# A change to a kernel

A Trainium2 kernel in raw Bass. Each change is traced through the code before it is run; then its result is given, and at the end why.

## The inputs

From the reference program:

~~~python
D_MODEL = 1024
BATCH = 1
SEQ = 256
DEPTH = 2
F32 = jnp.float32
EPS = 1e-6
MEM_LEN = 256
MAX_POS_OFFSET = 1024
SSM_WIDTH = 512
SSM_GROUP = 16
SSM_GROUPS = SSM_WIDTH // SSM_GROUP
SSM_STATE = 64
DT_MIN = 1e-3
DT_MAX = 1e-1
ATT_HEAD_DIM = 64
ATT_SLOTS = 4
DIL_PAIRS = ((128, 1), (512, 4), (2048, 16))
N_DIL = len(DIL_PAIRS)
ATT_HEADS = ATT_SLOTS * N_DIL
ATT_WIDTH = ATT_HEADS * ATT_HEAD_DIM
ATT_OUT = ATT_SLOTS * ATT_HEAD_DIM
BLOCK = 128
ROPE_THETA = 10000.0
X_HEADS = 4
X_HEAD_DIM = 128
X_WIDTH = X_HEADS * X_HEAD_DIM
N_BRANCH = 3
IN_COLS = SSM_WIDTH + 3 * ATT_WIDTH + X_WIDTH + N_BRANCH * D_MODEL
D_FF = 2816
N_EXPERTS = 8
TOP_K = 2
D_FF_EXPERT = 3584
N_DENSE = (DEPTH + 1) // 2
N_MOE = DEPTH // 2
kernel_name = 'hybrid_s5_dilated_memory_moe_block'
~~~

The reference program's inputs, by name, type and shape:

~~~text
x: float32 [1, 256, 1024]
mem: float32 [1, 256, 1024]
positions: int32 [1, 256]
norm_mix: float32 [2, 1024]
w_in: float32 [2, 1024, 6400]
ssm_a_re: float32 [2, 32, 64]
ssm_a_im: float32 [2, 32, 64]
ssm_log_dt: float32 [2, 32]
ssm_b_re: float32 [2, 32, 64, 16]
ssm_b_im: float32 [2, 32, 64, 16]
ssm_c_re: float32 [2, 32, 16, 64]
ssm_c_im: float32 [2, 32, 16, 64]
ssm_d: float32 [2, 512]
ssm_w_glu: float32 [2, 512, 1024]
w_ssm_out: float32 [2, 512, 1024]
att_q_norm: float32 [2, 64]
att_k_norm: float32 [2, 64]
w_att_out: float32 [2, 256, 1024]
norm_mem: float32 [2, 1024]
w_mem_kv: float32 [2, 1024, 1024]
mem_q_norm: float32 [2, 128]
mem_k_norm: float32 [2, 128]
w_mem_out: float32 [2, 512, 1024]
w_o: float32 [2, 1024, 1024]
norm_ffn: float32 [2, 1024]
ffn_w_gate: float32 [1, 1024, 2816]
ffn_w_up: float32 [1, 1024, 2816]
ffn_w_down: float32 [1, 2816, 1024]
moe_w_router: float32 [1, 1024, 8]
moe_w_gate: float32 [1, 8, 1024, 3584]
moe_w_up: float32 [1, 8, 1024, 3584]
moe_w_down: float32 [1, 8, 3584, 1024]
~~~

## The kernel

This version passes the check below. Parts that the changes do not touch are left out, as marked.

~~~python
import math
from contextlib import ExitStack
import numpy as np
import concourse.bass as bass
from concourse import mybir
F32 = mybir.dt.float32
F32R = mybir.dt.float32r
I32 = mybir.dt.int32
ALU = mybir.AluOpType
ACT = mybir.ActivationFunctionType
AX = mybir.AxisListType
P = 128
BANK = 512
# ... lines 14 to 21 left out
def decoder_trunk(nc, x_in, mem_in, positions, norm_mix, w_in, a_re, a_im, log_dt, b_re, b_im,
# ... lines 23 to 25 left out
    _, SEQ, D = x_in.shape
    MEM = mem_in.shape[1]
    L = norm_mix.shape[0]
    C = SEQ // P
    KD = D // P
    COLS = w_in.shape[2]
    GROUPS, STATE = a_re.shape[1:]
# ... lines 33 to 38 left out
    HD = g_q.shape[1]
    SLOTS = w_att_out.shape[1] // HD
    DIL = (1, 4, 16)
    SPAN = 128
    NG = len(DIL)
    HEADS = NG * SLOTS
    AW = HEADS * HD
# ... lines 46 to 50 left out
    NE = router.shape[2]
# ... lines 52 to 54 left out
    KT = TILE // BANK
# ... lines 56 to 60 left out
    NF = FF // 256
    FFN_TILES = 3 * NF
# ... lines 63 to 75 stand in the diff
    ctx = ExitStack()
    sems = {}
    def sem(name):
        if name not in sems:
            sems[name] = ctx.enter_context(nc.semaphore(name))
        return sems[name]
    def buffers(stack):
        return lambda name, shape, dt=F32: stack.enter_context(nc.sbuf_tensor(name, shape, dt))
    with ctx:
        sb = buffers(ctx)
        ps = ctx.enter_context(nc.psum_tensor("ps", [P, 8, BANK], F32))
        def renamed(name, shape, dt):
            with ExitStack() as place:
                return place.enter_context(nc.sbuf_tensor(name, shape, dt))
        sb("edge", [P, 224])
        x = sb("x", [P, C, D])
        end_halves = renamed("end_halves", [P, 2, BANK], F32R)
        end_hi, end_lo = end_halves[:, 0], end_halves[:, 1]
        h_hi = renamed("h_hi", [P, C, D], F32R)
# ... lines 95 to 109 stand in the diff
        ones = sb("ones", [P, P])
        before = sb("before", [P, P])
        ramp_i = sb("ramp_i", [P, SEQ], I32)
        ramp = sb("ramp", [P, SEQ])
# ... lines 114 to 116 left out
        gains = par[:, 0:3 * L * KD].rearrange("p (i l k) -> p i l k", i=3, l=L)
# ... lines 118 to 120 left out
        rs = sb("rs", [P, 4])
        half_neg = sb("half_neg", [P, 64])
        half_pi = sb("half_pi", [P, 1])
        mark = sb("mark", [P, 1])
# ... lines 125 to 132 stand in the diff
        mask = sb("mask", [P, NG * 3 * P])
# ... lines 134 to 143 left out
        soT_lo = renamed("soT_lo", [P, KS, SEQ], F32R)
        gT = mb("gT", [P, KS, SEQ])
# ... lines 146 to 152 stand in the diff
        cT = mb("cT", [P, NJ, 2, 2 * GCH])
        pos_i = mb("pos_i", [P, C], I32)
# ... lines 155 to 202 left out
        fb = buffers(ffn)
# ... lines 204 to 211 left out
        hT_hi = buffers(dense_only)("hT_hi", [P, KD, SEQ], F32R)
        hT_lo = buffers(dense_only)("hT_lo", [P, KD, SEQ], F32R)
        dense_only.close()
# ... lines 215 to 228 stand in the diff
        xe_lo = fb("xe_lo", [P, KD, P], F32R)
        y_rows = renamed("y_rows", [P, D], F32)
        y_hi = fb("y_hi", [P, D], F32R)
        y_part = renamed("y_part", [P, D], F32)
        y_lo = fb("y_lo", [P, D], F32R)
        disp_plain = renamed("disp_plain", [P, C, 2, P], F32)
        disp = fb("disp", [P, C, 2, P], F32R)
# ... lines 236 to 242 left out
        slot_of = fb("slot_of", [P, C, NE + 1])
# ... lines 244 to 251 left out
        slot_at = fb("slot_at", [P, C, NE])
        gate_at = fb("gate_at", [P, C, NE])
# ... lines 254 to 261 stand in the diff
            return pair if isinstance(pair, int) and pair < NE // 2 else pair - (NE // 2 - 1)
        def combines_before(e):
            return e - (NE - 1)
        def hidden_place(n):
# ... lines 266 to 275 stand in the diff
            return (3, 1)[n] if odd and group == 2 else (group + 2 * n) % 4
        SHORT_ROUNDS = tuple(tuple((odd, half, g) for half in range(2) for g in range(2)) for odd in range(2))
        DOWN_ROUNDS = (((0, 0, 0), (0, 0, 1), (0, 0, 2), (0, 1, 1)),
                       ((0, 1, 2), (1, 0, 1), (0, 1, 0), (1, 0, 2)),
# ... lines 280 to 295 stand in the diff
            return t.rearrange("p (b i j) -> p i b j", i=4, j=2 * GROUP)
# ... lines 297 to 301 left out
        def spread(a, axis, n):
            a = a.unsqueeze(axis)
            shape = list(a.shape)
            shape[axis] = n
            return a.to_broadcast(shape)
# ... lines 307 to 377 left out
        USES, MIDDLE = tile_uses()
# ... lines 379 to 385 left out
        def mixer_use(l, i):
            name, count = USES[i]
# ... lines 388 to 418 left out
        lparams = sem("layer_params_loaded")
# ... lines 420 to 426 stand in the diff
        EARLIER = [len(range(r, MIXED, R)) for r in range(R)] + [sum(n % R == r for n in PAIRS) for r in range(R)] + [0]
        EARLIER = [count + 1 for count in EARLIER]
# ... lines 429 to 445 left out
        def _(sp):
            def load(n, src, shift=0, blocks_=None, cols_=slice(None)):
                if n >= R:
# ... lines 449 to 451 left out
                    else:
                        name, count = USES[i]
# ... lines 454 to 471 left out
            for l in range(L):
# ... lines 473 to 475 left out
                if l == 0:
                    n0 = MIX_TILES
                    def load_pair(n, f, half, shift=0):
                        rows = slice(half * KT * P, (half + 1) * KT * P)
# ... lines 480 to 482 left out
                        sp.dma_start(v[:, :, 256:BANK], up).then_inc(up_full[n % R], 16)
# ... lines 484 to 495 left out
            sp.dma_start(rt[:], router[0].rearrange("(k p) e -> p k e", p=P)).then_inc(sem("router_loaded"), 16)
            sp.wait_ge(sem("slot_used"), L * (UNITS + 2))
            sp.wait_ge(sem("probsT_ready"), L * UNITS)
            experts_at = list(range(FIXED))
            def load_order():
                sp.wait_ge(sem("routed"), 1)
# ... lines 502 to 511 stand in the diff
                    sp.wait_ge(sem("mixer_hi_ready"), 2 * L * MIX_TILES)
                elif n == KD + RD - 2:
                    sp.wait_ge(sem("columns_done"), COL_TILES * L)
# ... lines 515 to 521 left out
                sp.dma_start(place, src).then_inc(arrived[0], 16)
            def load_down(n):
                if n >= RD:
                    sp.wait_ge(sem("down_tiles_used"), n - RD + 1)
                else:
                    sp.wait_ge(sem("hidden_tiles_used"), KD + (n - 2) % RD + 1)
# ... lines 528 to 533 left out
                sp.dma_start(ring_d[:, n % RD, :].rearrange("p (k n) -> p k n", n=D), src).then_inc(full_d[n % RD], 16)
# ... lines 535 to 590 left out
        def _(pool):
            built = sem("pool_chain")
            n = [0]
            def chain(ins):
                n[0] += 1
                ins.then_inc(built, 1)
                pool.wait_ge(built, n[0])
# ... lines 598 to 670 left out
            for c in range(C):
                for g in range(NG):
                    last = nc.gpsimd.affine_select(out=gmask(c, g), in_=gmask(c, g), compare_op=ALU.is_ge, fill=NEG,
                                                   base=c * P, pattern=[[-1, (c + 1) * P]], channel_multiplier=1)
# ... lines 675 to 686 left out
            for l in range(L):
# ... lines 688 to 722 left out
                rsqrt_mean(rs[:, 2:2 + C], ss[:, 2:2 + C], D, (sem("x_squared"), 2 * l + 2), sem("x_rs"))
                if l == 0:
                    load_matrices(nc.gpsimd, 1)
                    ssm_zeros(1)
                    second_input(1)
# ... lines 728 to 778 stand in the diff
            tr = [0]
# ... lines 780 to 806 left out
            def part(n, i, tiles, lhs, k_tile, width=BANK, between=None):
# ... lines 808 to 868 left out
                        pe.wait_ge(sem("memT_scaled"), 1)
# ... lines 870 to 1190 left out
            def experts():
# ... lines 1192 to 1215 left out
                nc.tensor.matmul(ps[:, 3, 2 * NE:3 * NE], ones_r[:], sel[:, 1, :], start=False,
# ... lines 1217 to 1224 stand in the diff
                            for c in range(C):
                                last = nc.tensor.matmul(o, part_[:, c, k * P:(k + 1) * P],
                                                        disp[:, c].rearrange("p i s -> p (i s)"),
                                                        start=i == 0 and c == 0, stop=i == 1 and c == C - 1,
                                                        skip_group_check=True)
                    last.then_inc(sem("gathered"), 1)
# ... lines 1231 to 1264 left out
                    last.then_inc(sem("split_used"), 1)
# ... lines 1266 to 1293 stand in the diff
                    e, own = h // 2, h // 2 % 2 * P
                    for k in range(KD):
                        n = hidden_tiles[0]
# ... lines 1297 to 1304 stand in the diff
                        for g in range(groups(e)):
                            for i in range(4):
                                last = nc.tensor.matmul(ps[GROUP * i:GROUP * (i + 1), banks + g, 0:BLOCK].rearrange(
# ... lines 1308 to 1310 left out
                                                        skip_group_check=True)
                        last.then_inc(sem("hidden_tiles_used"), 1)
                def gate_columns(h):
                    if h == 1:
                        pe.wait_ge(sem("gates_ready"), 1)
                    elif h > 1:
                        pe.wait_ge(sem("products_ready"), h)
# ... lines 1318 to 1322 left out
                def down_columns(h, part):
                    e = h // 2
                    pe.wait_ge(sem("aT_ready"), h + 1)
                    if h % 2 == 0 and part == 0 and e > 0:
                        pe.wait_ge(sem("y_taken"), e)
                    for i in ((0, 1, 2), (3, 4, 5, 6))[part]:
# ... lines 1329 to 1331 left out
                        pe.wait_ge(full_d[n % RD], 16 * (EARLIER[n % RD] + n // RD + 1))
                        w = ring_d[:, n % RD, :].rearrange("p (k n) -> p k n", n=D)
                        for round_ in down_rounds(e):
                            for q, (odd, half, g) in enumerate(round_):
                                only = g == 2
                                last = nc.tensor.matmul(ps[GROUP * q:GROUP * (q + 1), 4 + half, :],
# ... lines 1338 to 1340 left out
                                                        stop=end and (only or odd == 1), skip_group_check=True)
# ... lines 1342 to 1348 stand in the diff
                            last = nc.tensor.transpose(ps[:, 2, col:col + P], disp_plain[:, c, half, :], ident[:])
# ... lines 1350 to 1362 left out
                def first_pass():
# ... lines 1364 to 1374 stand in the diff
                            taken_transposes(*rows_at(h))
# ... lines 1376 to 1379 left out
                def expert(pair, odd, last_one):
# ... lines 1381 to 1391 left out
                    def step(f, shift, first, between=None, gathers=None):
# ... lines 1393 to 1395 left out
                        if gathers == 1:
                            pe.wait_ge(sem("xe_scaled"), 2 * gathers_before(pair + 1) + 1)
# ... lines 1398 to 1422 left out
                def first_gather():
# ... lines 1424 to 1440 stand in the diff
                    gate_first(2 * pair0 - NE)
# ... lines 1442 to 1458 left out
        def _(act):
# ... lines 1460 to 1889 left out
            def experts():
# ... lines 1891 to 1910 left out
                for c in range(C):
                    nc.scalar.activation(h_hi[:, c, :], x[:, c, :], ACT.Copy, scale=rs[:, 2 + c:3 + c]).then_inc(
                        sem("h_hi_ready"), 1)
# ... lines 1914 to 1917 left out
                def gathered_high(pair, odd, half):
                    k = slice(half * KT, (half + 1) * KT)
                    act.wait_ge(sem("xe_scaled"), 2 * gathers_before(pair) + 1 + half)
                    nc.scalar.activation(xe_hi[:, k], xe[:, k, odd * P:(odd + 1) * P], ACT.Copy).then_inc(
# ... lines 1922 to 1958 stand in the diff
                def expert(pair, odd, last_one):
# ... lines 1960 to 1968 left out
                    def act_hi(a, down_done, dst=aT_hi):
                        act.wait_ge(sem("actT_done"), a)
                        act.wait_ge(sem("split_used"), down_done)
                        nc.scalar.activation(dst[:, 0:BANK], ps[:, 2, :], ACT.Copy).then_inc(sem("aT_hi_ready"), 1)
# ... lines 1973 to 2003 left out
                def one_pass(pair0):
                    base = 2 * pair0 - NE
# ... lines 2006 to 2023 left out
        def _(dve):
# ... lines 2025 to 2027 left out
            def chain(ins):
                n[0] += 1
                ins.then_inc(done, 1)
                dve.wait_ge(done, n[0])
# ... lines 2032 to 2482 left out
                last.then_inc(sem("memT_scaled"), 1)
# ... lines 2484 to 2575 left out
            def gates_by_place():
# ... lines 2577 to 2579 left out
                for c in range(C):
                    chain(V.tensor_tensor(same, at_place[:], spread(gate[:, c, others], 1, SORTED), ALU.mult))
                    chain(V.tensor_reduce(gate_at[:, c, others], same, AX.X, ALU.add))
# ... lines 2583 to 2591 stand in the diff
                chain(V.tensor_reduce(rstat[:, 2:4], gate[:], AX.X, ALU.add))
# ... lines 2593 to 2605 stand in the diff
                    last.then_inc(sem("dispatch_ready"), 1)
                def scale_gathered(pair, half, bank=6):
                    k = slice(half * KT, (half + 1) * KT)
                    dve.wait_ge(sem("gathered"), 2 * gathers_before(pair) + 1 + half)
                    V.tensor_tensor(xe[:, k], ps[:, bank:bank + 2, :].rearrange("p b (k t) -> p (b k) t", t=2 * P),
                                    spread(gains[:, 2, 1, k], 2, 2 * P), ALU.mult).then_inc(sem("xe_scaled"), 1)
                def gathered_low(e, odd, half):
                    k = slice(half * KT, (half + 1) * KT)
                    dve.wait_ge(sem("xe_hi_ready"), 2 * e + 1 + half)
                    V.tensor_tensor(xe_lo[:, k], xe[:, k, odd * P:(odd + 1) * P], xe_hi[:, k].bitcast(F32),
                                    ALU.subtract).then_inc(sem("xe_ready"), 1)
# ... lines 2617 to 2627 left out
                def product(h):
                    dve.wait_ge(sem("hidden_tiles_used"), 2 * KD * (h + 1))
# ... lines 2630 to 2632 left out
                    for g in range(n):
                        up, gate_ = (t.rearrange("p (b j k) -> p b k j", j=GROUP, k=2)
                                     for t in (ps[:, bank + g, 0:BLOCK], gates[:, g]))
                        last = V.tensor_tensor(acts[:, g].rearrange("p (b k j) -> p b k j", k=2, j=GROUP), up, gate_,
# ... lines 2637 to 2652 stand in the diff
                        even, odd = (slice(GROUP * q, GROUP * (q + 1)) for q in (
# ... lines 2654 to 2659 left out
                        else:
                            for g in range(2):
                                q = down_quarter(1, g, 0)
# ... lines 2663 to 2682 stand in the diff
                            last = V.tensor_scalar(disp_plain[:, c, half, last_rows_of(half)], slot_ramp[:, 0:2 * GROUP],
                                                   slot_at[:, c, NE - 1:NE], None, ALU.is_equal)
                    last.then_inc(sem("dispatch_ready"), 1)
                def last_rows():
                    y = ps[:, 4:6, :].rearrange("p b n -> p (b n)")
                    for half, (high, low) in enumerate((("y_half_hi_ready", "y_half_ready"), ("y_hi_ready", "y_ready"))):
                        o = slice(half * BANK, (half + 1) * BANK)
# ... lines 2690 to 2720 stand in the diff
                    ci = combines_before(2 * pair + odd)
# ... lines 2722 to 2733 left out
                    if ahead_:
                        dve.wait_ge(sem("gathered"), 2 * gathers_before(pair) + 2)
# ... lines 2736 to 2768 left out
                def one_pass(pair0):
                    base = 2 * pair0 - NE
# ... lines 2771 to 2823 left out
~~~

## The check

Each version is built for the chip and then run in the instruction-level simulator with its race detector on. The run must end, and the outputs must be finite and agree with the reference within bounds. A version can fail by a data race, a semaphore race, a deadlock, NaN or inf, wrong values, a read of memory that it has not written, or a refusal by the build. The simulator fills memory that was never written with NaN and refuses most reads of bytes that still belong to an earlier tile. The race detector takes semaphore waits and drains, with what follows from them, as order. Queue order serves between TensorE's matmuls and transposes, except in the row-tile case below; on another engine it does not order a compute instruction's write after an earlier compute instruction's read, whatever the distance. It also counts as data races, when nothing orders them, two engines on one PSUM bank and 32-partition quadrant, reads included; two matmuls from different row tiles of one tiling mode into one bank and quadrant; and two Pool instructions in which different Q7 cores both read or both write the same 16 partitions, the cores being counted from each operand's start partition. A wait on an engine's compute instruction covers its earlier compute instructions. Most reads of SBUF or PSUM bytes last written under another tensor's name are refused, padding included.

## Change 1, to the kernel above

~~~diff
--- before.py
+++ after.py
@@ -63,13 +63,22 @@
     NFE = FE // BANK
     MOE_TILES = 6 * NFE
     CAP, GROUP = 3 * 32, 32
-    FIXED = 2
+    FIXED = 1
     SHORT = (FIXED, NE - 1)
     SORTED = NE - FIXED
     HALVES, BLOCK = 2 * NE, FE // 8
     WIDE = 4 * BLOCK
-    RH, RD = KD, 7
+    RH, RD = KD + 2, 7
     DOWN_TILES = FE // 2 // (2 * P)
+    HIDDEN = 2 * KD * HALVES - RD
+    PLACE = [m % RH for m in range(HIDDEN)]
+    ARRIVALS = [PLACE[:m + 1].count(PLACE[m]) for m in range(HIDDEN)]
+    PRIOR = [max((i for i in range(m) if PLACE[i] == PLACE[m]), default=None) for m in range(HIDDEN)]
+    def ring_index(n):
+        return n if n < KD else n - RD
+    def ring_tile(m):
+        return m if m < KD else m + RD
+    LANDED_USED = ring_tile(max(m for m in range(HIDDEN) if PLACE[m] < 3)) + 1
     assert BLOCK <= BANK and 2 * DOWN_TILES * 2 * P == FE and WIDE == 2 * DOWN_TILES * P
     assert COLS == IN_FULL * BANK + 256 and FF % 256 == 0 and FE % BANK == 0 and NF % 2 == 1
     assert FFN_TILES % H == 0 and MOE_TILES % RM == 0
@@ -95,15 +104,18 @@
         in_hi = renamed("in_hi", [P, KD, SEQ], F32R)
         h = sb("h", [P, C, D])
         xT_lo = renamed("xT_lo", [P, KD, SEQ], F32R)
+        with ExitStack() as idle_hidden:
+            buffers(idle_hidden)("hT_place", [P, WIDE])
+            gates = buffers(idle_hidden)("gates", [P, 3, BLOCK])
+            spare_place = buffers(idle_hidden)("spare_place", [P, WIDE])
         hT = sb("hT", [P, KD, SEQ])
-        normed = renamed("normed", [P, C, D], F32)
-        gates = renamed("gates", [P, 3, BLOCK], F32)
         xT_hi = sb("xT_hi", [P, KD, SEQ], F32R)
         ring_lo = renamed("ring_lo", [P, R, TILE], F32R)
         with ExitStack() as idle_ring:
             aT_last = buffers(idle_ring)("aT_last", [P, 2, BANK], F32R)
             h_lo = buffers(idle_ring)("h_lo", [P, C, D], F32R)
             xe = buffers(idle_ring)("xe", [P, KD, 2 * P])
+            taken = buffers(idle_ring)("taken", [P, D])
         last_hi, last_lo = aT_last[:, 0], aT_last[:, 1]
         ring = sb("ring", [P, R, TILE])
         ident = sb("ident", [P, P])
@@ -125,8 +137,7 @@
         rt = sb("rt", [P, KD, NE])
         sb("edge2", [P, 32])
         with ExitStack() as idle_memory:
-            gain_row = buffers(idle_memory)("gain_row", [P, D])
-            taken = buffers(idle_memory)("taken", [P, D])
+            memory_place = buffers(idle_memory)("memory_place", [P, WIDE])
         aT_end = renamed("aT_end", [P, 2 * DOWN_TILES, CAP], F32)
         memT = sb("memT", [P, KD, MEM])
         aT = renamed("aT", [P, 2 * DOWN_TILES, CAP], F32)
@@ -146,7 +157,7 @@
         last_ring = ExitStack()
         ring_e = buffers(last_ring)("ring_e", [P, RM - 1, TILE])
         last_ring.close()
-        ring_h = renamed("ring_h", [P, RH - 1, WIDE], F32)
+        ring_h = renamed("ring_h", [P, KD - 1, WIDE], F32)
         gT_hi = renamed("gT_hi", [P, KS, SEQ], F32R)
         bT = mb("bT", [P, NJ // 4, 2, P])
         gT_lo = renamed("gT_lo", [P, KS, SEQ], F32R)
@@ -215,14 +226,13 @@
         before_r = fb("before_r", [P, P], F32R)
         ones_r = fb("ones_r", [P, P], F32R)
         slot_ramp = fb("slot_ramp", [P, P])
-        routes = fb("routes", [P, C, NE, 4], F32R)
-        token_i = fb("token_i", [P, C], I32)
-        token = fb("token", [P, C])
-        spare_row = fb("spare_row", [P, 1])
-        slot_values = fb("slot_values", [P, 2, 2, 4])
-        row_of = fb("row_of", [P, 2])
-        row_i = fb("row_i", [P, 2, 2], I32)
-        slot_gate = fb("slot_gate", [P, 2, 2])
+        before_row = fb("before_row", [P, NE])
+        limit = fb("limit", [P, NE])
+        row_of = fb("row_of", [P, C, NE])
+        own_row = fb("own_row", [P, C, NE])
+        pick = fb("pick", [P, 2, C])
+        row_i = fb("row_i", [P, 2, C], I32)
+        weight = fb("weight", [P, 2, C])
         last_dispT = fb("last_dispT", [P, 2, C * P], F32R)
         acts = renamed("acts", [P, 3, BLOCK], F32)
         xe_hi = fb("xe_hi", [P, KD, P], F32R)
@@ -254,8 +264,14 @@
         spill = fb("spill", [P, NE])
         ffn.close()
         TURNS = MOE_TILES // RM
-        sums = nc.dram_tensor("sums", [SEQ + P, D], F32).ap()
-        rows = nc.dram_tensor("rows", [SEQ + P, D], F32).ap()
+        def groups(e):
+            return 2 if e in SHORT else 3
+        def slots(e):
+            return GROUP * groups(e)
+        def first_row(e):
+            return 1 + sum(slots(i) for i in range(e))
+        slot_rows = nc.dram_tensor("slot_rows", [first_row(NE - 1), D], F32).ap()
+        landed = ring_h[:].rearrange("p r n -> p (r n)")[:, 0:2 * C * D].rearrange("p (i c d) -> p i c d", c=C, d=D)
         def by_rows(t):
             return t.rearrange("(c p) d -> p c d", p=P)
         def gathers_before(pair):
@@ -266,10 +282,12 @@
             if KD <= n < KD + RD:
                 r = (n - KD + 2) % RD
                 return ring_d[:, r, 0:WIDE], (full_d[r], 16 * EARLIER[r])
-            m = n if n < KD else n - RD
-            return hidden_tile(m % RH), (full_h[m % RH], 16 * (m // RH + 1))
+            m = ring_index(n)
+            return hidden_tile(PLACE[m]), (full_h[PLACE[m]], 16 * ARRIVALS[m])
         def hidden_tile(k):
-            return ring_h[:, k, :] if k < RH - 1 else hT[:].rearrange("p k t -> p (k t)")[:, 0:WIDE]
+            if k >= KD:
+                return (spare_place[:], memory_place[:])[k - KD]
+            return ring_h[:, k, :] if k < KD - 1 else hT[:].rearrange("p k t -> p (k t)")[:, 0:WIDE]
         def down_rounds(e):
             return DOWN_ROUNDS if groups(e) == 3 else SHORT_ROUNDS
         def down_quarter(n, group, odd):
@@ -280,16 +298,14 @@
                        ((1, 0, 0), (1, 1, 2), (1, 1, 0), (1, 1, 1)))
         def taken_blocks(part):
             return range(part * KT, (part + 1) * KT)
-        def groups(e):
-            return 2 if e in SHORT else 3
-        def slots(e):
-            return GROUP * groups(e)
         def last_rows_of(half):
             return slice(2 * GROUP * half, 2 * GROUP * (half + 1))
         def rows_at(h):
             return (h // 2 + 1, h % 2) if 2 <= h < HALVES - 2 else None
-        def slots_at(h):
-            return 0 if h == 1 else h // 4 + 1 if h % 4 == 2 and h < HALVES - 2 else None
+        def gathered_at(h):
+            if h == 1:
+                return FIXED
+            return h // 2 + 1 if h % 2 == 0 and 2 <= h < HALVES - 2 else None
         def activations(h):
             return aT if h < HALVES - 1 else aT_end
         def by_quarters(t):
@@ -420,7 +436,7 @@
         N_SMALL = 7
         BASE = [0, MIX_TILES + FFN_TILES]
         full_h = [sem(f"expert_tile_arrived_{r}") for r in range(RH)]
-        FIRST_PASS = [len(range(r, 2 * KD * HALVES - RD, RH)) for r in range(RH)]
+        FIRST_PASS = [PLACE.count(r) for r in range(RH)]
         full_d = [*full, *up_full, sem("last_place_arrived")]
         MIXED = BASE[1] + MIX_TILES
         PAIRS = [MIX_TILES + i for i in range(4)] + [MIX_TILES + 3 * f - 1 + i for f in range(2, NF) for i in range(2)]
@@ -502,10 +518,10 @@
                 for i in range(SORTED):
                     experts_at.append(sp.value_load(order_i[0:1, i:i + 1], min_val=0, max_val=NE - 1))
             def load_hidden(n):
-                if n >= KD + RD:
-                    before_ = n - RD - RH
-                    sp.wait_ge(sem("hidden_tiles_used"), before_ + 1 + (0 if before_ < KD else RD))
-                elif n == RH - 1:
+                in_ring = not KD <= n < KD + RD
+                if in_ring and PRIOR[ring_index(n)] is not None:
+                    sp.wait_ge(sem("hidden_tiles_used"), ring_tile(PRIOR[ring_index(n)]) + 1)
+                elif n == KD - 1:
                     sp.wait_ge(sem("logits_done"), 1)
                 elif n == KD:
                     sp.wait_ge(sem("merged_ready"), 2 * L)
@@ -728,51 +744,21 @@
                     second_output(1)
                     rotary_gains(1)
             def expert_rows():
-                pool.wait_ge(sem("memT_scaled"), 1)
-                pool.dma_start(gain_row[:], norm_ffn[1:2, :].to_broadcast([P, D])).then_inc(sem("gain_row_loaded"), 16)
-                pool.wait_ge(sem("h_ready"), C)
-                pool.wait_ge(sem("h_hi_ready"), C)
-                chain(nc.gpsimd.iota(token_i[:], pattern=[[P, C]], base=0, channel_multiplier=1))
-                chain(nc.gpsimd.tensor_copy(token[:], token_i[:]))
-                nc.gpsimd.tensor_scalar(spare_row[:], token[:, 0:1], float(SEQ), None, ALU.add)
-                nc.gpsimd.tensor_copy(routes[:, :, :, 0], spread(token[:], 2, NE))
-                nc.gpsimd.tensor_copy(routes[:, :, :, 1], ones[:, 0:C * NE].rearrange("p (c e) -> p c e", c=C)).then_inc(
-                    sem("route_rows_ready"), 1)
-                pool.dma_start(by_rows(sums[0:SEQ]), x[:]).then_inc(sem("rows_stored"), 16)
-                pool.dma_start(sums[SEQ:SEQ + P], x[:, 0, :]).then_inc(sem("rows_stored"), 16)
-                def slot_indices(pair):
-                    pool.wait_ge(sem("slot_values_taken"), pair + 1)
-                    v = slot_values[:, pair % 2]
-                    chain(nc.gpsimd.tensor_scalar(row_of[:], v[:, :, 1], -1.0, 1.0, ALU.mult, ALU.add))
-                    chain(nc.gpsimd.tensor_tensor(row_of[:], row_of[:], spare_row[:].to_broadcast([P, 2]), ALU.mult))
-                    chain(nc.gpsimd.tensor_tensor(row_of[:], row_of[:], v[:, :, 0], ALU.add))
-                    if pair > 1:
-                        pool.wait_ge(sem("rows_added"), 16 * 2 * (pair - 1))
-                    chain(nc.gpsimd.tensor_copy(row_i[:, pair % 2], row_of[:]))
-                    nc.gpsimd.tensor_tensor(slot_gate[:, pair % 2], v[:, :, 2], v[:, :, 3], ALU.add).then_inc(
-                        sem("slots_ready"), 1)
-                def row_index(e):
-                    return bass.IndirectOffsetOnAxis(row_i[0:slots(e), e // 2 % 2, e % 2:e % 2 + 1], 0)
-                pool.wait_ge(sem("rows_normed"), 1)
-                pool.dma_start(by_rows(rows[0:SEQ]), normed[:]).then_inc(sem("rows_stored"), 16)
-                pool.dma_start(rows[SEQ:SEQ + P], normed[:, 0, :]).then_inc(sem("rows_stored"), 16)
-                slot_indices(0)
-                pool.wait_ge(sem("rows_stored"), 16 * 4)
-                for e in range(NE):
-                    if e % 2 == 1 and e < NE - 1:
-                        slot_indices(e // 2 + 1)
-                    if 1 <= e < NE - 1:
-                        if e > 1:
-                            pool.wait_ge(sem("rows_transposed"), 2 * (e - 1))
-                        pool.indirect_dma_start(taken[0:slots(e + 1)], None, rows, row_index(e + 1)).then_inc(sem("rows_taken"), 16)
-                    if e > 0:
-                        pool.wait_ge(sem("rows_ready"), e)
-                        if e > 1:
-                            pool.wait_ge(sem("rows_added"), 16 * (e - 1))
-                        pool.indirect_dma_start(sums, row_index(e - 1), y_rows[0:slots(e - 1)], None, compute_op=ALU.add).then_inc(
-                            sem("rows_added"), 16)
-                pool.wait_ge(sem("rows_added"), 16 * (NE - 1))
-                pool.dma_start(x[:], by_rows(sums[0:SEQ])).then_inc(sem("x_summed"), 16)
+                pool.wait_ge(sem("h_ready"), C + 1)
+                chain(nc.gpsimd.memset(y_part[0:1, :], 0.0))
+                pool.dma_start(slot_rows[0:1, :], y_part[0:1, :]).then_inc(sem("rows_stored"), 16)
+                for e in range(NE - 1):
+                    pool.wait_ge(sem("y_taken"), e + 1)
+                    pool.dma_start(slot_rows[first_row(e):first_row(e + 1), :], y_rows[0:slots(e)]).then_inc(
+                        sem("rows_stored"), 16)
+                pool.wait_ge(sem("token_rows_known"), 1)
+                pool.wait_ge(sem("rows_stored"), 16 * NE)
+                pool.wait_ge(sem("hidden_tiles_used"), LANDED_USED)
+                for i in range(2):
+                    for c in range(C):
+                        pool.indirect_dma_start(landed[:, i, c], None, slot_rows,
+                                                bass.IndirectOffsetOnAxis(row_i[:, i, c:c + 1], 0)).then_inc(
+                            sem("rows_landed"), 16)
             expert_rows()
         @block.tensor
         def _(pe):
@@ -1217,8 +1203,8 @@
                                  stop=True).then_inc(sem("places_done"), 1)
                 keep_busy(4)
                 def gather(pair, half, bank=6):
-                    pe.wait_ge(sem("dispatch_ready"), pair + 2)
-                    pe.wait_ge(sem("h_ready"), C)
+                    pe.wait_ge(sem("dispatch_ready"), pair + 3)
+                    pe.wait_ge(sem("h_ready"), C + 1)
                     for k in range(half * KT, (half + 1) * KT):
                         o = ps[:, bank + k % KT // 2, k % 2 * 2 * P:(k % 2 + 1) * 2 * P]
                         for i, part_ in enumerate((h_hi, h_lo)):
@@ -1266,28 +1252,28 @@
                 def gate_first(e):
                     pe.wait_ge(sem("silu_done"), NF + NFE * e)
                     hidden(0, FFN_TILES, MOE_TILES * e, e)
-                def slot_rows(pair):
-                    pe.wait_ge(sem("dispatch_ready"), pair + 1)
-                    if pair > 0:
-                        pe.wait_ge(sem("slot_values_taken"), pair)
-                    if pair == 0:
-                        pe.wait_ge(sem("routes_ready"), 1)
-                        pe.wait_ge(sem("route_rows_ready"), 1)
-                    for i in range(2):
-                        for c in range(C):
-                            last = nc.tensor.matmul(ps[:, 3, 4 * i:4 * i + 4], disp[:, c, i, :],
-                                                    routes[:, c, 2 * pair + i, :], start=c == 0, stop=c == C - 1,
-                                                    skip_group_check=True)
-                    last.then_inc(sem("slot_values_done"), 1)
-                def taken_transposes(e, part):
-                    pe.wait_ge(sem("rows_taken"), 16 * (e - 1))
-                    if e > 2:
-                        pe.wait_ge(sem("xe_taken"), 2 * (e - 3) + part + 1)
+                def gather_rows(e):
+                    pe.wait_ge(sem("dispatch_ready"), e // 2 + 2)
+                    if e == FIXED:
+                        pe.wait_ge(sem("products_ready"), 1)
+                    else:
+                        pe.wait_ge(sem("xe_taken"), 2 * (e - FIXED) + 1)
+                    for half in range(2):
+                        o = slice(half * BANK, (half + 1) * BANK)
+                        for i, part_ in enumerate((h_hi, h_lo)):
+                            for c in range(C):
+                                last = nc.tensor.matmul(ps[:, 6 + half, :], disp[:, c, e % 2, :], part_[:, c, o],
+                                                        start=i == 0 and c == 0, stop=i == 1 and c == C - 1)
+                    last.then_inc(sem("rows_gathered"), 1)
+                def row_transposes(e, part):
                     for i, k in enumerate(taken_blocks(part)):
                         last = nc.tensor.transpose(ps[:, 6 + part, i * CAP:i * CAP + slots(e)],
                                                    taken[0:slots(e), k * P:(k + 1) * P],
                                                    ident[0:slots(e), 0:slots(e)])
-                    last.then_inc(sem("rows_transposed"), 1)
+                    return last
+                def taken_transposes(e, part):
+                    pe.wait_ge(sem("rows_taken"), e - FIXED + 2)
+                    row_transposes(e, part).then_inc(sem("rows_transposed"), 1)
                 hidden_tiles = [0]
                 down_tiles = [0]
                 def columns_product(h, banks):
@@ -1297,8 +1283,8 @@
                         hidden_tiles[0] += 1
                         if h == 0 and k % KT == 0:
                             pe.wait_ge(sem("xe_scaled"), k // KT + 1)
-                        elif h > 2 and h % 2 == 0 and k % KT == 0:
-                            pe.wait_ge(sem("xe_taken"), 2 * (e - 2) + k // KT + 1)
+                        elif h >= 2 * FIXED and h % 2 == 0 and k % KT == 0:
+                            pe.wait_ge(sem("xe_taken"), 2 * (e - FIXED) + k // KT + 2)
                         place, arrived = hidden_place(n)
                         pe.wait_ge(*arrived)
                         w = by_quarters(place)
@@ -1342,7 +1328,7 @@
                         last.then_inc(sem("down_tiles_used"), 1)
                 def last_dispatch():
                     pe.wait_ge(sem("products_ready"), HALVES)
-                    pe.wait_ge(sem("dispatch_ready"), NE // 2 + 1)
+                    pe.wait_ge(sem("dispatch_ready"), NE // 2 + 2)
                     for half in range(2):
                         for c in range(C):
                             col = (half * C + c) * P
@@ -1364,11 +1350,14 @@
                     first_gather()
                     for h in range(HALVES):
                         gate_columns(h)
-                        if slots_at(h) is not None:
-                            slot_rows(slots_at(h))
+                        if gathered_at(h) is not None:
+                            gather_rows(gathered_at(h))
                         if h > 0:
                             down_columns(h - 1, 0)
                         up_columns(h)
+                        if h == 1:
+                            for part in range(2):
+                                taken_transposes(FIXED, part)
                         if h > 0:
                             down_columns(h - 1, 1)
                         if rows_at(h) is not None:
@@ -1424,17 +1413,17 @@
                     pe.wait_ge(sem("dispatch_ready"), 1)
                     pe.wait_ge(sem("h_hi_ready"), C)
                     for half in range(2):
+                        o = slice(half * BANK, (half + 1) * BANK)
                         for i, part_ in enumerate((h_hi, h_lo)):
                             for c in range(C):
-                                if i == 1 and half == 0:
-                                    pe.wait_ge(sem("h_ready"), c + 1)
-                                for k in range(half * KT, (half + 1) * KT):
-                                    o = ps[:, 6 - 2 * half + k % KT // 2, k % 2 * 2 * P:(k % 2 + 1) * 2 * P]
-                                    last = nc.tensor.matmul(o, part_[:, c, k * P:(k + 1) * P],
-                                                            disp[:, c].rearrange("p i s -> p (i s)"),
-                                                            start=i == 0 and c == 0 and k % 2 == 0,
-                                                            stop=i == 1 and c == C - 1, skip_group_check=True)
-                        last.then_inc(sem("gathered"), 1)
+                                if i == 1:
+                                    pe.wait_ge(sem("h_ready"), c + 1 + half * (c == C - 1))
+                                last = nc.tensor.matmul(ps[:, 6 + half, :], disp[:, c, 0, :], part_[:, c, o],
+                                                        start=i == 0 and c == 0, stop=i == 1 and c == C - 1)
+                        last.then_inc(sem("rows_gathered"), 1)
+                    for half in range(2):
+                        pe.wait_ge(sem(("rows_taken", "xe_taken")[half]), 1)
+                        row_transposes(0, half).then_inc(sem("gathered"), 1)
                 def one_pass(pair0):
                     gather(pair0, 0)
                     gather(pair0, 1, 4)
@@ -1922,37 +1911,35 @@
                         sem("xe_hi_ready"), 1)
                 def gate_silu(h):
                     act.wait_ge(sem("hidden_tiles_used"), 2 * KD * h + KD)
-                    if h == 0:
-                        act.wait_ge(sem("rows_stored"), 16 * 4)
-                    else:
+                    if h > 0:
                         act.wait_ge(sem("products_ready"), h)
                     n = groups(h // 2)
                     nc.scalar.activation(gates[:, 0:n], ps[:, 0:n, 0:BLOCK], ACT.Silu).then_inc(sem("gates_ready"), 1)
                 def take_rows(e, part):
-                    act.wait_ge(sem("rows_transposed"), 2 * (e - 2) + part + 1)
+                    act.wait_ge(sem("rows_transposed"), 2 * (e - FIXED) + part + 1)
                     own = e % 2 * P
-                    nc.scalar.activation(xe[:, part * KT:(part + 1) * KT, own:own + slots(e)],
-                                         ps[:, 6 + part, 0:KT * CAP].rearrange("p (k t) -> p k t", t=CAP)[:, :, 0:slots(e)],
-                                         ACT.Copy).then_inc(sem("xe_taken"), 1)
-                def take_slots(pair):
-                    act.wait_ge(sem("slot_values_done"), pair + 1)
-                    if pair > 1:
-                        act.wait_ge(sem("slots_ready"), pair - 1)
-                    nc.scalar.activation(slot_values[:, pair % 2].rearrange("p i v -> p (i v)"), ps[:, 3, 0:8],
-                                         ACT.Copy).then_inc(sem("slot_values_taken"), 1)
+                    for i, k in enumerate(taken_blocks(part)):
+                        last = nc.scalar.activation(xe[:, k, own:own + slots(e)],
+                                                    ps[:, 6 + part, i * CAP:i * CAP + slots(e)], ACT.Copy,
+                                                    scale=gains[:, 2, 1, k:k + 1])
+                    last.then_inc(sem("xe_taken"), 1)
                 def last_rows():
                     act.wait_ge(sem("dispatchT_done"), 1)
                     nc.scalar.activation(flat(last_dispT), ps[:, 2, :], ACT.Copy).then_inc(sem("dispatchT_ready"), 1)
-                    act.wait_ge(sem("rows_added"), 16 * (NE - 1))
+                    act.wait_ge(sem("rows_stored"), 16 * NE)
                     act.wait_ge(sem("down_tiles_used"), DOWN_TILES * HALVES)
                     for half, done in enumerate(("y_half_hi_ready", "y_hi_ready")):
                         o, r = slice(half * BANK, (half + 1) * BANK), last_rows_of(half)
                         nc.scalar.activation(y_hi[r, o], ps[r, 4 + half, :], ACT.Copy).then_inc(sem(done), 1)
                 def first_pass():
+                    act.wait_ge(sem("rows_gathered"), 2)
+                    nc.scalar.activation(taken[0:slots(0), BANK:D], ps[0:slots(0), 7, :], ACT.Copy).then_inc(
+                        sem("xe_taken"), 1)
                     for h in range(HALVES):
                         gate_silu(h)
-                        if slots_at(h) is not None:
-                            take_slots(slots_at(h))
+                        if h == 1:
+                            for part in range(2):
+                                take_rows(FIXED, part)
                         if rows_at(h) is not None:
                             take_rows(*rows_at(h))
                     last_rows()
@@ -2583,9 +2570,18 @@
             def normed_rows_low(c):
                 dve.wait_ge(sem("x_rs"), 2 * L)
                 dve.wait_ge(sem("h_hi_ready"), c + 1)
-                V.scalar_tensor_tensor(out=h_lo[:, c, :], in0=x[:, c, :], scalar=rs[:, 2 + c:3 + c],
-                                       in1=h_hi[:, c, :].bitcast(F32), op0=ALU.mult, op1=ALU.subtract).then_inc(
-                                           sem("h_ready"), 1)
+                if c < C - 1:
+                    V.scalar_tensor_tensor(out=h_lo[:, c, :], in0=x[:, c, :], scalar=rs[:, 2 + c:3 + c],
+                                           in1=h_hi[:, c, :].bitcast(F32), op0=ALU.mult, op1=ALU.subtract).then_inc(
+                                               sem("h_ready"), 1)
+                    return
+                for half in range(2):
+                    o = slice(half * BANK, (half + 1) * BANK)
+                    V.scalar_tensor_tensor(out=h_lo[:, c, o], in0=x[:, c, o], scalar=rs[:, 2 + c:3 + c],
+                                           in1=h_hi[:, c, o].bitcast(F32), op0=ALU.mult, op1=ALU.subtract).then_inc(
+                                               sem("h_ready"), 1)
+                dve.wait_ge(sem("rows_gathered"), 1)
+                V.tensor_copy(taken[0:slots(0), 0:BANK], ps[0:slots(0), 6, :]).then_inc(sem("rows_taken"), 1)
             def route_weights():
                 dve.wait_ge(sem("routes_exp"), 1)
                 chain(V.tensor_tensor(gate[:], lg[:], sel[:].bitcast(F32), ALU.mult))
@@ -2593,13 +2589,27 @@
                 chain(V.reciprocal(rstat[:, 2:4], rstat[:, 2:4]))
                 chain(V.tensor_tensor(gate[:], gate[:], spread(rstat[:, 2:4], 2, NE), ALU.mult))
                 gates_by_place()
-                chain(V.tensor_copy(routes[:, :, :, 2], gate_at[:]))
-                V.tensor_tensor(routes[:, :, :, 3], gate_at[:], routes[:, :, :, 2].bitcast(F32), ALU.subtract).then_inc(
-                    sem("routes_ready"), 1)
+            def token_rows():
+                for e in range(NE):
+                    V.memset(before_row[:, e:e + 1], float(first_row(e) - 1))
+                    last = V.memset(limit[:, e:e + 1], float(slots(e) if e < NE - 1 else 0))
+                chain(last)
+                chain(V.tensor_tensor(row_of[:], slot_at[:], spread(before_row[:], 1, C), ALU.add))
+                V.scalar_tensor_tensor(out=row_of[:], in0=slot_at[:], scalar=0.0, in1=row_of[:], op0=ALU.is_gt, op1=ALU.mult)
+                chain(V.tensor_tensor(own_row[:], slot_at[:], spread(limit[:], 1, C), ALU.is_le))
+                chain(V.tensor_tensor(row_of[:], row_of[:], own_row[:], ALU.mult))
+                V.tensor_reduce(pick[:, 0], row_of[:], AX.X, ALU.max)
+                chain(V.tensor_reduce(pick[:, 1], row_of[:], AX.X, ALU.add))
+                chain(V.tensor_tensor(pick[:, 1], pick[:, 1], pick[:, 0], ALU.subtract))
+                V.tensor_copy(row_i[:], pick[:]).then_inc(sem("token_rows_known"), 1)
+                for i in range(2):
+                    chain(V.tensor_tensor(own_row[:], row_of[:], spread(pick[:, i], 2, NE), ALU.is_equal))
+                    chain(V.tensor_tensor(own_row[:], own_row[:], gate_at[:], ALU.mult))
+                    chain(V.tensor_reduce(weight[:, i], own_row[:], AX.X, ALU.add))
             def experts():
                 route()
-                def dispatch(e, of=slot_of):
-                    for i in range(2):
+                def dispatch(e, of=slot_of, own=range(2)):
+                    for i in own:
                         for c in range(C):
                             last = V.tensor_scalar(disp[:, c, i, :], slot_ramp[:], of[:, c, bass.ds(e + i, 1)],
                                                    None, ALU.is_equal)
@@ -2637,16 +2647,13 @@
                                                ALU.mult)
                     last.then_inc(sem("products_ready"), 1)
                     dve.wait_ge(sem("products_ready"), h + 1)
-                    if h == HALVES - 1:
-                        dve.wait_ge(sem("rows_transposed"), 2 * (NE - 2))
-                    elif h > 0:
+                    if 0 < h < HALVES - 1:
                         dve.wait_ge(sem("down_tiles_used"), DOWN_TILES * h)
                     V.transpose(activations(h)[:].rearrange("p b (g s) -> p g b s", g=3)[:, 0:n],
                                 acts[:, 0:n].rearrange("p g (b j) -> p g b j", j=GROUP)).then_inc(sem("aT_ready"), 1)
                 def expert_rows(e):
                     dve.wait_ge(sem("down_tiles_used"), 2 * DOWN_TILES * (e + 1))
-                    if e > 0:
-                        dve.wait_ge(sem("rows_added"), 16 * e)
+                    dve.wait_ge(sem("rows_stored"), 16 * (e + 1))
                     third = slice(2 * GROUP, 3 * GROUP)
                     for half in range(2):
                         o = slice(half * BANK, (half + 1) * BANK)
@@ -2663,20 +2670,21 @@
                                 last = V.tensor_copy(y_rows[GROUP * g:GROUP * (g + 1), o],
                                                      ps[GROUP * q:GROUP * (q + 1), 5, :])
                     last.then_inc(sem("y_taken"), 1)
-                    dve.wait_ge(sem("y_taken"), e + 1)
-                    dve.wait_ge(sem("slots_ready"), e // 2 + 1)
-                    r = slice(0, slots(e))
-                    V.tensor_scalar(y_rows[r], y_rows[r], slot_gate[r, e // 2 % 2, e % 2:e % 2 + 1], None,
-                                    ALU.mult).then_inc(sem("rows_ready"), 1)
+                def add_token_rows():
+                    dve.wait_ge(sem("rows_landed"), 16 * 2 * C)
+                    for i in range(2):
+                        for c in range(C):
+                            last = V.scalar_tensor_tensor(x[:, c, :], landed[:, i, c], weight[:, i, c:c + 1], x[:, c, :],
+                                                          ALU.mult, ALU.add)
+                        chain(last)
                 def clear_last_rows():
-                    dve.wait_ge(sem("rows_added"), 16 * (NE - 1))
+                    dve.wait_ge(sem("rows_stored"), 16 * NE)
                     for y in (y_hi, y_lo):
                         for half in range(2):
                             r = last_rows_of(1 - half)
                             V.tensor_scalar(y[r, half * BANK:(half + 1) * BANK],
                                             ones[r, 0:1].to_broadcast([2 * GROUP, BANK]), 0.0, None, ALU.mult)
                 def last_dispatch():
-                    dve.wait_ge(sem("slot_values_done"), NE // 2)
                     for half in range(2):
                         for c in range(C):
                             V.memset(disp_plain[:, c, half, last_rows_of(1 - half)], 0.0)
@@ -2690,31 +2698,42 @@
                         r = last_rows_of(half)
                         dve.wait_ge(sem(high), 1)
                         V.tensor_tensor(y_lo[r, o], y[r, o], y_hi[r, o].bitcast(F32), ALU.subtract).then_inc(sem(low), 1)
-                    dve.wait_ge(sem("x_summed"), 16)
                     add_rows(NE - 1, NE - 1, ADD_BY_HALVES, gate_at)
+                def take_gathered(e):
+                    if e > FIXED:
+                        dve.wait_ge(sem("rows_transposed"), 2 * (e - FIXED))
+                    dve.wait_ge(sem("rows_gathered"), e - FIXED + 3)
+                    r = slice(0, slots(e))
+                    for half in range(2):
+                        o = slice(half * BANK, (half + 1) * BANK)
+                        last = V.tensor_copy(taken[r, o], ps[r, 6 + half, :])
+                    last.then_inc(sem("rows_taken"), 1)
                 def first_pass():
-                    dispatch(0)
+                    dispatch(0, own=range(FIXED))
                     normed_rows_low(1)
                     for half in range(2):
-                        scale_gathered(0, half, 6 - 2 * half)
-                    dve.wait_ge(sem("gain_row_loaded"), 16)
-                    for c in range(C):
-                        last = V.scalar_tensor_tensor(out=normed[:, c, :], in0=x[:, c, :], scalar=rs[:, 2 + c:3 + c],
-                                                      in1=gain_row[:], op0=ALU.mult, op1=ALU.mult)
-                    last.then_inc(sem("rows_normed"), 1)
+                        k = slice(half * KT, (half + 1) * KT)
+                        dve.wait_ge(sem("gathered"), half + 1)
+                        V.tensor_tensor(xe[:, k, 0:slots(0)],
+                                        ps[:, 6 + half, 0:KT * CAP].rearrange("p (k t) -> p k t", t=CAP)[:, :, 0:slots(0)],
+                                        spread(gains[:, 2, 1, k], 2, slots(0)), ALU.mult).then_inc(sem("xe_scaled"), 1)
                     expert_order()
+                    dispatch(0, slot_at, range(FIXED, 2))
                     route_weights()
+                    token_rows()
                     for h in range(HALVES):
                         e, odd = h // 2, h % 2
                         if odd == 0 and e % 2 == 1 and e < NE - 1:
-                            dve.wait_ge(sem("slot_values_done"), e // 2 + 1)
                             dispatch(e + 1, slot_at)
+                        if gathered_at(h) is not None:
+                            take_gathered(gathered_at(h))
                         if h == HALVES - 2:
                             last_dispatch()
                         product(h)
                         if odd == 0 and e > 0:
                             expert_rows(e - 1)
                     clear_last_rows()
+                    add_token_rows()
                     last_rows()
                 def expert(e_here, pair, odd, first_one, last_one):
                     e = 2 * pair + odd - NE
~~~

### Trace

1. Hunks in order.
 - Constants: `FIXED` 2 to 1, so `SHORT` is (1, 7). `RH` is 10, and `PLACE`, `ARRIVALS`, `PRIOR`, `LANDED_USED` are new.
 - SBUF: `gates` and `spare_place` move over hT/xT_hi/ring, `taken` goes into the ring, and `memory_place` lies over memT. `normed` and `gain_row` go.
 - fb: `routes` and its companions give way to `before_row`, `limit`, `row_of`, `own_row`, `pick`, `row_i`, `weight`.
 - DRAM: `slot_rows` replaces `sums` and `rows`, and `landed` views ring_h.
 - SP: `load_hidden` waits by `PRIOR`.
 - Pool: stores expert rows, then gathers by token.
 - PE: `gather_rows` and `row_transposes` replace `slot_rows`. The first gather is by rows.
 - ACT: `take_rows` scales by gains, and half of the first copy moves here. Waits on rows_stored change.
 - DVE: `token_rows`, `take_gathered`, `add_token_rows` are added. `h_ready` totals 3, and several waits go.

2. Numbers: KD=8, C=2, NE=8, BLOCK=448, WIDE=1792, HALVES=16. Seven `full_d` places give R=3, and the ring is consistent with TILE=2048 and KT=4. HIDDEN=256-7=249. Slots are 96, 64, 96 x5, then 64.

3. Space. From hT: hT_place 0..1792, gates 1792..3136, spare_place 3136..4928 floats. hT and xT_hi end at 4096, so spare_place takes ring floats 0..832, inside aT_last's 1024. h_lo starts at ring+1024 and is untouched. aT_last 1024 + h_lo 2048 + xe 2048 + taken 1024 = 6144 = 3 x 2048, an exact fit. Place 7 uses only hT[0:1792], so gates does not meet it. The fb set shrinks.

4. Does a first load into place 8 or 9 (n=15, 16) meet live mixer bytes? `PRIOR` is None, so neither waits by itself. Place 7 at n=7 waits `logits_done`. That is a PE instruction of the layer-1 router, behind every mixer matmul that read xT_hi or ring_lo, and behind PE's wait for `memT_scaled`. The printed formulas put n=7 ahead of n=15, but the loop over n is left out. Nothing printed contradicts the order.

5. Reloads. m=10 (n=17) has PRIOR 0 and waits hidden_tiles_used 1. m=18 (n=25) has PRIOR 8 and waits 16, since ring_tile(8)=15. m=248 has PRIOR 238 and waits 246. Arrivals for m=10 are 2 on place 0, so 32. Correct.

6. Does aT_end (over memory_place) lose its guard? `product(15)` waits hidden_tiles_used 2*8*16=256 before its transpose, so place 9 is finished. The removed rows_transposed wait belonged to the old `taken`, which no longer lies there.

7. First gather. DVE posts h_ready 1, 2, 3. PE waits 1 and 2 for half 0, then 1 and 3 for half 1, writing banks 6 and 7. rows_gathered 1 releases the DVE copy of bank 6 into taken[:, 0:512]. rows_gathered 2 releases the ACT copy of bank 7. Transposes wait rows_taken 1 and xe_taken 1, so each bank has been read before it is overwritten. They give gathered 1 and 2, then xe_scaled 1 and 2, which `columns_product(0)` awaits.

8. dispatch_ready runs 1 (own 0), 2 (own 1), 3 at h=2, 4 at h=6, 5 at h=10, 6 for the last. `gather_rows` for e=1, 2, 3, 4, 6, 7 wants 2, 3, 3, 4, 5, 5. Last dispatch wants 6 and the later gather of pair 4 wants 7. Overwriting disp at h=2 follows rows_gathered 3, awaited by DVE at h=1. All meet.

9. Is there a cycle at h=1? PE gather_rows(1) waits products_ready 1, already posted by product(0), and DVE then takes rows_gathered 3 and posts rows_taken 2. PE finishes the up columns and transposes, and rows_transposed reaches 2. ACT runs gate_silu(1), then take_rows(1) posts xe_taken 2 and 3. PE at h=2 wants xe_taken 3 for gather_rows(2), and 2 and 3 for the columns. No cycle. A middle trip, h=4: gather_rows(3) wants xe_taken 5, posted at h=2 and 3, and the copy waits rows_transposed 4. Last, e=7 at h=12: rows_gathered 9, rows_taken 8, transposes at h=12 and 13. It closes.

10. Is xe overwritten early? Expert 2 writes columns 0..96 after rows_transposed 3, a PE instruction behind expert 0's h=1 columns. Expert 3 writes 128 onward after expert 1's h=3. Fine.

11. Pool stores. The zero row gives rows_stored 16, and DVE waits 16*(e+1) before filling y_rows. y_taken e+1 then releases each store, so only one DMA is in flight on this semaphore. It ends at 16*8=128, awaited by Pool, ACT and DVE before reuse. The Trainium skill's DMA page wants the full count for landed data, and these waits have it.

12. Landing. `landed` is 4096 floats, places 0..2 of ring_h. The last tile there is m=242, n=249, so Pool waits 250. Four gathers post 64 and DVE waits 64. Could a later pass load ring_e over landed? Those SP lines are left out, so no fault is shown.

13. Values. slot_rows has 641 rows, 0..640, all written. `row_of` is slot plus first_row-1, masked by slot>0 and slot<=limit. Max and sum minus max give the two rows exactly. A dropped choice points to row 0, whose product is zero whatever weight falls on it. Row scaling by gains moves to take_rows and the first xe multiply, so it happens once. Adding into x is chained per i, then the last expert is added.

14. DVE neighbours. In token_rows every dependent read follows a chain wait, and the wait on the last memset covers earlier ones. dispatch(0, slot_at, own 1) now follows `expert_order()` directly. That function's closing lines are left out, so whether its slot_at write is waited for is not visible.

15. Operands: the F32R matmul is 128x512 in one bank, transposes write 4 x 96 = 384 floats, ACT scale is a [128,1] operand, and Pool touches no PSUM. All legal.

16. Forecast: a pass. The riskiest new access is the gather landing in ring_h, closed by hidden_tiles_used 250 and rows_landed 64. Doubt remains over the unseen end of expert_order and the loads of later passes.

Verdict before the run: it passes the check (chance of passing: 71 in 100).

### Result

The version passed the check. It also gave the right result on a Trainium2 chip.

## Why change 1 passed

A near version failed with a data race:

~~~text
RaceCondition: Single-core race (core 0)
WRITE(zero_row) without proper synchronization with prior op WRITE(spare_place) that updates expert_tile_arrived_8 to 16, but this WRITE only waited on expert_tile_arrived_8 >= 0. The prior op is SDMA packets on HWDGE queue of SP (qSPDynamicHW) engines 0,1,2,3,4,5,6,7,8,9,10,11,12,13,14,15 (#163 on engine 0).
Prior Instruction I-300 :  SP DMACopy out=[dt.float32@spare_place_set:[[1792, 128], [1, 1792]]] in=[dt.float32@in_moe_w_up_set+3211264:[[3584, 128], [1, 1792]]] queue=qSPDynamicHW mode=Copy oob_is_err=True cce_op=AluOpType.bypass single_packet=False ant_dge_precooked=True  update:S[expert_tile_arrived_8]+=16
[cut]
~~~

From that version to this one (the hunks that bear on the fault; 3 others are left out):

~~~diff
--- before.py
+++ after.py
@@ -118,6 +118,4 @@
             taken = buffers(idle_ring)("taken", [P, D])
         last_hi, last_lo = aT_last[:, 0], aT_last[:, 1]
-        with ExitStack() as idle_ring:
-            zero_row = buffers(idle_ring)("zero_row", [1, D])
         ring = sb("ring", [P, R, TILE])
         ident = sb("ident", [P, P])
@@ -746,9 +746,9 @@
             def expert_rows():
                 pool.wait_ge(sem("h_ready"), C + 1)
-                chain(nc.gpsimd.memset(zero_row[:], 0.0))
-                pool.dma_start(slot_rows[0:1, :], zero_row[:]).then_inc(sem("rows_stored"), 16)
+                chain(nc.gpsimd.memset(y_part[0:1, :], 0.0))
+                pool.dma_start(slot_rows[0:1, :], y_part[0:1, :]).then_inc(sem("rows_stored"), 16)
                 for e in range(NE - 1):
                     pool.wait_ge(sem("y_taken"), e + 1)
-                    pool.dma_start(slot_rows[1 + e * CAP:1 + e * CAP + slots(e), :], y_rows[0:slots(e)]).then_inc(
+                    pool.dma_start(slot_rows[first_row(e):first_row(e + 1), :], y_rows[0:slots(e)]).then_inc(
                         sem("rows_stored"), 16)
                 pool.wait_ge(sem("token_rows_known"), 1)
@@ -2655,6 +2654,5 @@
                 def expert_rows(e):
                     dve.wait_ge(sem("down_tiles_used"), 2 * DOWN_TILES * (e + 1))
-                    if e > 0:
-                        dve.wait_ge(sem("rows_stored"), 16 * (e + 1))
+                    dve.wait_ge(sem("rows_stored"), 16 * (e + 1))
                     third = slice(2 * GROUP, 3 * GROUP)
                     for half in range(2):
~~~

The fragile new bytes are the zero row's source. Here it is `y_part[0:1, :]`, which takes the bytes later named `y_lo`. It is cleared by `chain(nc.gpsimd.memset(y_part[0:1, :], 0.0))` and stored with `rows_stored` reaching 16. DVE's `expert_rows(0)` waits `16 * (e + 1)` = 16, so the store has ended before that function works on its rows. `clear_last_rows`, which writes `y_lo`, waits `16 * NE` = 128.

The near version put `zero_row` at the start of the ring, floats 0 to 1023. `spare_place` begins 3136 floats above hT and ends at 4928, so it covers ring floats 0 to 831. SP loads it with no reuse wait (`PRIOR` is None for m=8), and Pool waited only `h_ready`, which says nothing about that DMA. The message names this pair: `WRITE(zero_row)` against `WRITE(spare_place)`, with `expert_tile_arrived_8 >= 0` where the load takes it to 16. Moving the zeros to `y_part` removes the overlap, and dropping `if e > 0:` adds the wait for expert 0. What that wait alone prevents is not run. The rule, that a write over a DMA's destination must be ordered after that DMA's completion, comes from the message and agrees with the Trainium skill's DMA page.

The trace in hindsight. The forecast was right. Step 11 came nearest to the deciding point, with `rows_stored` at 16, 16*(e+1) and 128, but it tied the wait to `y_rows` and never asked which bytes hold the zero row. Step 3 had placed `spare_place` over ring floats 0 to 832, the overlap that broke the near version. Steps 5, 8, 9 and 12 recount correctly: 246, 6, 5 and 250. Steps 4, 12 and 14 rested partly on left-out lines: the load order, the later loads over `landed`, and the end of `expert_order`. The pass settles these for the simulated run, and the right result on the chip shows no harm in that run.

To carry over. When idle bytes are given to a DMA prefetch place, check every other small buffer laid over the same bytes, including a one-row source, for a wait on that DMA's completion. When such a buffer moves, check the first later writer of its new bytes, trip zero included.
